# A change to a kernel

A Trainium2 kernel in Tile. Each change is traced through the code before it is run; then its result is given, and at the end why.

## The inputs

From the reference program:

~~~python
D_MODEL = 1024
BATCH = 1
SEQ = 512
DEPTH = 1
DEC_BATCH = 1
DEC_SEQ = 1024
PAST_LEN = 128
D_POOL = D_MODEL // 2
D_RWKV = D_MODEL - D_POOL
POOL_WINDOWS = (2, 4, 8, 16)
N_POOL_GROUPS = len(POOL_WINDOWS)
POOL_GROUP = D_POOL // N_POOL_GROUPS
HEAD_DIM = 64
N_HEADS = D_RWKV // HEAD_DIM
R_DECAY = 64
R_AAA = 64
R_GATE = 160
N_DIR = 2
D_FF = 2816
P_RWKV = 3 * D_RWKV + N_DIR * R_DECAY + N_DIR * R_AAA + R_GATE
P_IN = D_POOL + P_RWKV
N_MOD = 9
RMS_EPS = 1e-6
GN_EPS = 64e-5
L2_EPS = 1e-12
kernel_name = "hybrid_pool_rwkv7_macaron_encoder"
_drawn_inputs = setup_inputs
def setup_inputs(seed: int = 0) -> dict:
    key = jax.random.key(seed)
    ks = iter(jax.random.split(key, 48))
    f32 = jnp.float32
    nrm = lambda shape, scale: scale * jax.random.normal(next(ks), shape, f32)
    L, D, F = DEPTH, D_MODEL, D_FF
    return {
        "x_prompt": nrm((BATCH, SEQ, D), 1.0),
        "x_sample": nrm((DEC_BATCH, DEC_SEQ, D), 1.0),
        "c_prompt": nrm((BATCH, D), 1.0),
        "c_sample": nrm((DEC_BATCH, D), 1.0),
        "ada_w": nrm((L, D, N_MOD * D), 0.5 * D ** -0.5),
        "ada_b": nrm((L, N_MOD * D), 0.01),
        "n1_pre": 1.0 + nrm((L, D), 0.05),
        "n1_post": 1.0 + nrm((L, D), 0.05),
        "f1_w1": nrm((L, D, F), D ** -0.5),
        "f1_w3": nrm((L, D, F), D ** -0.5),
        "f1_w2": nrm((L, F, D), F ** -0.5),
        "nm_pre": 1.0 + nrm((L, D), 0.05),
        "nm_post": 1.0 + nrm((L, D), 0.05),
        "w_in": nrm((L, D, P_IN), D ** -0.5),
        "shift_mu": jax.random.uniform(next(ks), (L, P_RWKV), f32),
        "pool_w": nrm((L, N_POOL_GROUPS, POOL_GROUP, POOL_GROUP), POOL_GROUP ** -0.5),
        "pool_scale": 1.0 + nrm((L, D_POOL), 0.1),
        "w0": -1.0 + nrm((L, N_DIR, D_RWKV), 0.5),
        "w2": nrm((L, N_DIR, R_DECAY, D_RWKV), R_DECAY ** -0.5),
        "a0": nrm((L, N_DIR, D_RWKV), 0.5),
        "a2": nrm((L, N_DIR, R_AAA, D_RWKV), 0.5 * R_AAA ** -0.5),
        "g2": nrm((L, R_GATE, D_RWKV), R_GATE ** -0.5),
        "k_k": 0.85 + nrm((L, D_RWKV), 0.05),
        "k_a": 1.0 + nrm((L, D_RWKV), 0.05),
        "r_k": nrm((L, D_RWKV), 0.5),
        "lnx_g": 1.0 + nrm((L, D_RWKV), 0.05),
        "lnx_b": nrm((L, D_RWKV), 0.01),
        "w_out": nrm((L, D, D), D ** -0.5),
        "n2_pre": 1.0 + nrm((L, D), 0.05),
        "n2_post": 1.0 + nrm((L, D), 0.05),
        "f2_w1": nrm((L, D, F), D ** -0.5),
        "f2_w3": nrm((L, D, F), D ** -0.5),
        "f2_w2": nrm((L, F, D), F ** -0.5),
    }
def setup_inputs(seed=0):
    import zlib
    import numpy as np
    out = dict(_drawn_inputs(seed))
    spreads = {}
    factors = {'ada_b': 4.013,
     'n1_pre': 4.813,
     'n1_post': 6.992,
     'nm_pre': 2.693,
     'nm_post': 3.946,
     'pool_scale': 13.205,
     'w2': 3.737,
     'k_k': 64.0,
     'k_a': 4.307,
     'lnx_g': 64.0,
     'lnx_b': 64.0,
     'n2_pre': 5.64,
     'n2_post': 7.981,
     'w0': 6.266}
    for name, (base, spread) in spreads.items():
        noise = np.random.default_rng([zlib.crc32(name.encode()), seed]).standard_normal(out[name].shape)
        drawn = base * np.exp(spread * noise) if base else spread * noise
        out[name] = __import__('jax').numpy.asarray(drawn.astype(out[name].dtype))
    for name, factor in factors.items():
        out[name] = (out[name] * factor).astype(out[name].dtype)
    return out
~~~

## The kernel

This version passes the check below. Parts that the changes do not touch are left out, as marked.

~~~python
import math
from contextlib import ExitStack
import concourse.bass as bass
import concourse.tile as tile
from concourse import mybir
from concourse.masks import make_identity
from concourse._compat import with_exitstack
F32 = mybir.dt.float32
F32R = mybir.dt.float32r
I32 = mybir.dt.int32
AF = mybir.ActivationFunctionType
ALU = mybir.AluOpType
PSUM = bass.MemoryType.PSUM
DRAM = bass.MemoryType.DRAM
P = 128
D = 1024
KT = D // P
DFF = 2816
NF = DFF // P
TB = 512
L = 64
NC = TB // L
DECAY_C = math.exp(-0.5)
RMS_EPS = 1e-6
GN_EPS = 64e-5
L2_EPS = 1e-12
WINDOWS = (2, 4, 8, 16)
PAD = 8
def rev(ap):
    a = [list(x) for x in ap.ap]
    st, n = a[-1]
    a[-1] = [-st, n]
    return bass.AP(tensor=ap.tensor, offset=ap.offset + st * (n - 1), ap=a)
@with_exitstack
def encoder_kernel(ctx, tc, x_prompt, x_sample, c_prompt, c_sample, ada_w, ada_b, n1_pre, n1_post,
# ... lines 36 to 39 left out
    V, S, G, T = nc.vector, nc.scalar, nc.gpsimd, nc.tensor
    ctx.enter_context(tc.manual_schedule())
    uid = [0]
    def nm(s):
        uid[0] += 1
        return f"{s}{uid[0]}"
    cp = ctx.enter_context(tc.tile_pool(name="const", bufs=1))
    mp = ctx.enter_context(tc.tile_pool(name="main", bufs=1))
    pm = ctx.enter_context(tc.tile_pool(name="pmain", bufs=1, space=PSUM))
    ps = ctx.enter_context(tc.tile_pool(name="pside", bufs=1, space=PSUM))
    dp = ctx.enter_context(tc.tile_pool(name="scratch", bufs=1, space=DRAM))
    def ct(shape, dt=F32, name="c"):
        n = nm(name)
        return cp.tile(shape, dt, name=n, tag=n)
    def dt_(shape, name="d"):
        n = nm(name)
        return dp.tile(shape, F32, name=n, tag=n)
    def mt(shape, tag, bufs, dt=F32, pool=None):
        return (pool or mp).tile(shape, dt, name=nm(tag), tag=tag, bufs=bufs)
    def pt(shape, tag, bufs, pool=None):
        return (pool or pm).tile(shape, F32, name=nm(tag), tag=tag, bufs=bufs)
    class Proc:
        def __init__(self, gen, prio):
            self.gen, self.prio, self.ready, self.cond = gen, prio, 0.0, None
    procs = []
    clock = [0.0]
    def spawn(gen, prio):
        procs.append(Proc(gen, prio))
    def run_until(stop):
        while not stop():
            for p_ in procs:
                if p_.cond is not None and p_.cond():
                    p_.cond = None
            live = [p_ for p_ in procs if p_.cond is None]
            assert live
            now = [p_ for p_ in live if p_.ready <= clock[0]]
            if now:
                p_ = min(now, key=lambda q: q.prio)
            else:
                p_ = min(live, key=lambda q: q.ready)
                clock[0] = p_.ready
            try:
                r = next(p_.gen)
            except StopIteration:
                procs.remove(p_)
                continue
            if callable(r):
                p_.cond = r
            else:
                clock[0] += r[0]
                p_.ready = clock[0] + r[1]
    flags = set()
    def has(*k):
        return lambda: all(x in flags for x in k)
    def mm(out, lhsT, rhs, start=True, stop=True):
        T.matmul(out, lhsT, rhs, start=start, stop=stop, skip_group_check=True)
    def tr(out, in_, ident_):
        T.transpose(out, in_, ident_)
# ... lines 98 to 123 left out
    for gi, w in enumerate(WINDOWS):
        for i in range(w // 2):
            G.memset(edge[:, gi, 0, i:i + 1], float(w) / float(w // 2 + i))
        for i in range(w // 2 - 1):
            G.memset(edge[:, gi, 1, i:i + 1], float(w) / float(w - 1 - i))
    sc = ct([P, KT, 2], name="silu_c")
    rowsC = mt([P, P], "sq", 2)
    def rows_in(dst, r0, ap, n):
        nc.scalar.dma_start(dst[r0:r0 + n, :], ap.rearrange("(r q) -> r q", q=P))
# ... lines 133 to 180 left out
    modT = ct([P, 72, 2], name="modT")
    coef = ct([P, 9, KT, 2], name="coef")
    def ada_finish(g):
        vec = lambda i: vA[:, 72 + 8 * i:80 + 8 * i].unsqueeze(2).to_broadcast([P, KT, 2])
        lo = modT[:, 16 * g:16 * g + 8, :]
        hi = modT[:, 16 * g + 8:16 * g + 16, :] if g < 4 else None
        pre = lambda o, m, i: V.scalar_tensor_tensor(coef[:, o], m, 1.0, vec(i), ALU.add, ALU.mult)
        post = lambda o, m, i, c: V.scalar_tensor_tensor(coef[:, o], m, c, vec(i), ALU.mult, ALU.mult)
# ... lines 189 to 203 left out
    def ada_gen(pool, groups, lag, hook=None):
        items = [(g, kt) for g in groups for kt in range(KT)]
        tiles = {}
        def load(i):
            if i < len(items):
                g, kt = items[i]
                n = 2048 if g < 4 else 1024
                t = mt([P, 2048], "ada", 3, pool=pool)
                nc.sync.dma_start(t[:, 0:n], ada_w[0, kt * P:(kt + 1) * P, g * 2048:g * 2048 + n])
                tiles[i] = t
# ... lines 214 to 216 left out
        for i, (g, kt) in enumerate(items):
            load(i + 2)
            nch = 4 if g < 4 else 2
            if kt == 0:
                po = pt([P, TB], "s0", 1, pool=ps)
            t = tiles.pop(i)
            for j in range(nch):
                mm(po[32 * j:32 * j + 2, :], sc[:, kt, :], t[:, j * TB:(j + 1) * TB],
                   start=(kt == 0), stop=(kt == KT - 1))
            if hook and i == 1:
                hook()
            yield 250 * nch, lag
            if kt == KT - 1:
                if mr is None:
                    mr = mt([P, TB], "modrow", 1, pool=pool)
# ... lines 232 to 246 left out
    class WStream:
        def __init__(self, items):
            self.items, self.raw, self.out = items, {}, {}
            self.i, self.nl, self.ns = 0, 0, 0
        def load(self, upto):
            while self.nl <= min(upto, len(self.items) - 1):
                t = mt([P, TB], "wraw", 5)
                vw, src = self.items[self.nl]
                nc.sync.dma_start(t.rearrange("p (k f) -> p k f", f=P) if vw else t, src)
                self.raw[self.nl] = t
                self.nl += 1
        def split(self, upto):
            while self.ns <= min(upto, len(self.items) - 1):
                self.load(self.ns)
                t = self.raw.pop(self.ns)
                wh = mt([P, TB], "whi", 5, F32R)
                wl = mt([P, TB], "wlo", 5, F32R)
                S.activation(wh, t, AF.Copy)
                G.tensor_tensor(wl, t, wh.bitcast(F32), ALU.subtract)
                self.out[self.ns] = (wh, wl)
                self.ns += 1
        def get(self):
            i = self.i
            self.i += 1
            self.split(i + 3)
            self.load(i + 8)
            return self.out.pop(i)
    def cols(w, c0):
        v = w[0, :, c0:c0 + P].rearrange("(k p) f -> p k f", p=P)
        return [(True, v[:, 0:4, :]), (True, v[:, 4:8, :])]
    def ffn_items(w1, w3, w2):
        up = lambda f: cols(w1, f * P) + cols(w3, f * P)
        row = lambda f, e: (False, w2[0, f * P:(f + 1) * P, e * TB:(e + 1) * TB])
        down = lambda c: [row(2 * c + i, e) for e in range(2) for i in range(2)]
        it = []
        for c in range(NF // 2 - 1):
            it += up(2 * c) + (down(c - 1) if c else []) + up(2 * c + 1)
        c = NF // 2 - 1
        return it + up(2 * c) + up(2 * c + 1) + down(c - 1) + down(c)
    zcols = [("w", 0, 2048), ("a", 0, 2176), ("g", 0, 2304), ("g2", 0, 2336)]
    for j in range(4):
        zcols += [("k", j, 1024 + j * P), ("r", j, 512 + j * P), ("v", j, 1536 + j * P)]
    zcols += [("p", j, j * P) for j in range(4)]
    NAHEAD = 5
    def z_order(ahead):
        o = [("z", c, [0]) for c in range(ahead)] + [("z", c, [1]) for c in range(ahead)]
        for c in range(ahead, len(zcols)):
            if c == max(ahead, 4):
                o.append(("g",))
            o.append(("z", c, [0, 1]))
        return o
    def z_items(order):
        return [i for x in order if x[0] == "z" for i in cols(w_in, zcols[x[1]][2])]
    zoS, zoP = z_order(NAHEAD), z_order(0)
    o_items = [i for j in range(KT) for i in cols(w_out, j * P)]
    F1, F2 = ffn_items(f1_w1, f1_w3, f1_w2), ffn_items(f2_w1, f2_w3, f2_w2)
    ws = WStream(F1 + F1 + z_items(zoS) + F1 + z_items(zoP) + o_items + F2 + o_items + o_items + F2 + F2)
    held = set()
    def take(k):
        yield lambda: k not in held
        held.add(k)
    def give(k):
        held.remove(k)
    def rsqrt(x, n, tag="ry", bufs=2):
        t = mt([P, 16], "rt", 2)
        y = mt([P, 16], tag, bufs)
        V.tensor_scalar(t[:, 0:n].bitcast(I32), x.bitcast(I32), 1, None, op0=ALU.logical_shift_right)
        V.tensor_scalar(y[:, 0:n].bitcast(I32), t[:, 0:n].bitcast(I32), -1, 0x5F3759DF, op0=ALU.mult, op1=ALU.add)
        for _ in range(4):
            V.scalar_tensor_tensor(t[:, 0:n], y[:, 0:n], -0.5, x, ALU.mult, ALU.mult)
            V.tensor_tensor(t[:, 0:n], t[:, 0:n], y[:, 0:n], ALU.mult)
            V.scalar_tensor_tensor(y[:, 0:n], t[:, 0:n], 1.5, y[:, 0:n], ALU.add, ALU.mult)
        return y[:, 0:n]
    class Sumsq:
        def __init__(self):
            self.acc = self.pend = None
        def add(self, ap):
            self.flush()
            if self.acc is None:
                self.acc = mt([P, TB], "acc", 1)
                S.activation(self.acc, ap, AF.Square)
            else:
                self.pend = mt([P, TB], "ss", 1)
                S.activation(self.pend, ap, AF.Square)
        def flush(self):
            if self.pend is not None:
                V.tensor_tensor(self.acc, self.acc, self.pend, ALU.add)
                self.pend = None
        def finish(self):
            self.flush()
            pr = pt([P, TB], "y", 2)
            for j in range(4):
                mm(pr[:, j:j + 1], self.acc[:, j * P:(j + 1) * P], ones_col)
            ms = mt([P, 16], "ms", 2)
            V.tensor_scalar(ms[:, 0:4], pr[:, 0:4], 1.0 / D, RMS_EPS, op0=ALU.mult, op1=ALU.add)
            self.r = rsqrt(ms[:, 0:4], 4, "rstat", 6)
    def bcast(r):
        pb = pt([P, TB], "y", 2)
        for j in range(4):
            tr(pb[:, j * P:(j + 1) * P], r[:, j:j + 1].to_broadcast([P, P]), ident)
        rb = mt([P, TB], "rb", 1)
        S.activation(rb, pb, AF.Copy)
        return rb
    NB = 3
    GROUP = (1, 1, 0)
    xs = [dt_([KT, P, TB], "xs") for _ in range(NB)]
    XIN = (x_sample[0, 0:TB, :], x_sample[0, TB:2 * TB, :], x_prompt[0])
    YOUT = (y_sample[0, 0:TB, :], y_sample[0, TB:2 * TB, :], y_prompt[0])
    stats, hbuf, ybuf = {}, {}, {}
    tailp = []
    zq = []
    def xload(src, kt):
        t = mt([P, TB], "xk", 3)
        nc.scalar.dma_start(t, src[kt])
        return t
    def xget_of(src):
        nxt = {kt: xload(src, kt) for kt in range(2)}
        def get(kt):
            if kt + 2 < KT:
                nxt[kt + 2] = xload(src, kt + 2)
            return nxt.pop(kt)
        return get
    def h_tiles(key, pool=None):
        hbuf[key] = (mt([P, KT, TB], "hh", 1, F32R, pool), mt([P, KT, TB], "hl", 1, F32R, pool))
        return hbuf[key]
    def prenorm(key, stat, xget, ci, g, pool=None, fast=False):
        yield from take("norm")
        if xget is None:
            xget = xget_of(xs[key[1]])
        rb = bcast(stat)
        yield 440, 1500
        hh, hl = h_tiles(key, pool)
        yield from take("sq")
        prev = None
        for kt in range(KT + 1):
            if kt < KT:
                t = mt([P, TB], "sq", 2)
                V.tensor_tensor(t, xget(kt), rb, ALU.mult)
                S.activation(t, t, AF.Identity, bias=coef[:, ci + 1, kt, g:g + 1], scale=coef[:, ci, kt, g:g + 1])
                S.activation(hh[:, kt, :], t, AF.Copy)
            if kt:
                V.tensor_tensor(hl[:, kt - 1, :], prev, hh[:, kt - 1, :].bitcast(F32), ALU.subtract)
            prev = t
            yield 0, 1300
        give("sq")
        give("norm")
        flags.add(key)
    def xin_gen(b, pool, keep=None):
        acc = mt([P, TB], "xacc", 1, pool=pool)
        def load(tt):
            xt = mt([P, D], "xst", 2, pool=pool)
            nc.sync.dma_start(xt, XIN[b][tt * P:(tt + 1) * P, :])
            return xt
        nxt = load(0)
        yield 0, 6000
        for tt in range(4):
            xt, nxt = nxt, (load(tt + 1) if tt < 3 else None)
            tsl = slice(tt * P, (tt + 1) * P)
            for hf in range(2):
                px = pt([P, TB], "sM", 2, pool=ps)
                for k4 in range(4):
                    kt = hf * 4 + k4
                    tr(px[:, k4 * P:(k4 + 1) * P], xt[:, kt * P:(kt + 1) * P], ident)
                if keep is not None:
                    xo = keep[:, hf * 4:hf * 4 + 4, tsl]
                else:
                    xo = mt([P, 4, P], "xk", 3)
                S.activation(xo, px.rearrange("p (k t) -> p k t", t=P), AF.Copy)
                nc.scalar.dma_start(xs[b][hf * 4:hf * 4 + 4, :, tsl].rearrange("k p t -> p k t"), xo)
                sq = mt([P, 4, P], "xsq", 1, pool=pool)
                V.tensor_tensor(sq, xo, xo, ALU.mult)
                V.tensor_tensor(sq[:, 0:2, :], sq[:, 0:2, :], sq[:, 2:4, :], ALU.add)
                if hf == 0:
                    V.tensor_tensor(acc[:, tsl], sq[:, 0, :], sq[:, 1, :], ALU.add)
                else:
                    V.tensor_tensor(sq[:, 0, :], sq[:, 0, :], sq[:, 1, :], ALU.add)
                    V.tensor_tensor(acc[:, tsl], acc[:, tsl], sq[:, 0, :], ALU.add)
                yield 440, 1500
        sq = Sumsq()
        sq.acc = acc
        sq.finish()
        stats[("x1", b)] = sq.r
        yield 20, 2000
        flags.add(("x1", b))
    def mm3(out, w, h, sl, first, last):
        (wh, wl), (hh, hl) = w, h
        mm(out, wh[:, sl], hh, start=first, stop=False)
        mm(out, wh[:, sl], hl, start=False, stop=False)
        mm(out, wl[:, sl], hh, start=False, stop=last)
    def dense(out, w, h):
        for kt in range(KT):
            if kt % 4 == 0:
                w_ = ws.get() if w is None else w[kt // 4]
            q = (kt % 4) * P
            mm3(out, w_, (h[0][:, kt, :], h[1][:, kt, :]), slice(q, q + P), kt == 0, kt == KT - 1)
            yield 650, 0
    def post_gen(b, stage, y, sq, ci, last=False):
        g = GROUP[b]
        yield from take("norm")
        xget = xget_of(xs[b])
        sq.finish()
        yield 20, 2200
        rb = bcast(sq.r)
        yield 440, 1300
        sq2 = Sumsq()
        for kt in range(KT):
            xk = xget(kt)
            V.tensor_tensor(y[:, kt, :], y[:, kt, :], rb, ALU.mult)
            V.scalar_tensor_tensor(y[:, kt, :], y[:, kt, :], coef[:, ci, kt, g:g + 1], xk, ALU.mult, ALU.add)
            if not last:
                sq2.add(y[:, kt, :])
                nc.scalar.dma_start(xs[b][kt], y[:, kt, :])
                yield 0, 1900
            else:
                yield 0, 1400
                px = pt([P, TB], "y", 2)
                for tt in range(4):
                    tr(px[:, tt * P:(tt + 1) * P], y[:, kt, tt * P:(tt + 1) * P], ident)
                xt = mt([P, 4, P], "rb2", 2, pool=tailp[0]) if tailp else mt([P, 4, P], "s", 1)
                S.activation(xt.rearrange("p t f -> p (t f)"), px, AF.Copy)
                nc.sync.dma_start(YOUT[b][:, kt * P:(kt + 1) * P].rearrange("(t p) f -> p t f", p=P), xt)
                yield 440, 0
        if last:
            pass
        else:
            yield 0, 1500
            sq2.finish()
            stats[(stage, b)] = sq2.r
            yield 20, 1500
        give("acc")
        give("norm")
        flags.add((stage, b))
    def ffn_gen(b, which, key, on_h_free=None, ypool=None):
        yield has(key)
        yield lambda: not zq and "zfin" not in held
        hh, hl = hbuf[key]
        y = None
        gt = {}
        def uv(f):
            pu = pt([P, TB], "u", 1)
            yield from dense(pu, None, (hh, hl))
            s = mt([P, TB], "s", 1)
            S.activation(s, pu, AF.Silu)
            pv_ = pt([P, TB], "v", 1)
            yield from dense(pv_, None, (hh, hl))
            V.tensor_tensor(s, s, pv_, ALU.mult)
            gh = mt([P, TB], "gh", 4, F32R)
            gl = mt([P, TB], "gl", 4, F32R)
            S.activation(gh, s, AF.Copy)
            V.tensor_tensor(gl, s, gh.bitcast(F32), ALU.subtract)
            gt[f] = (gh, gl)
        sq = Sumsq()
        def yacc(c):
            nonlocal y
            if c == 0:
                y = mt([P, KT, TB], "y", 1, pool=ypool)
            for d in range(KT):
                if d % 4 == 0:
                    wa = ws.get()
                    wb = ws.get()
                py = pt([P, TB], "y", 2)
                sl = slice((d % 4) * P, (d % 4) * P + P)
                mm3(py, wa, gt[2 * c], sl, True, False)
                mm3(py, wb, gt[2 * c + 1], sl, False, True)
                if c == 0:
                    S.activation(y[:, d, :], py, AF.Copy)
                else:
                    V.tensor_tensor(y[:, d, :], y[:, d, :], py, ALU.add)
                if c == NF // 2 - 1:
                    sq.add(y[:, d, :])
                yield 1300, 0
            del gt[2 * c], gt[2 * c + 1]
        NCH = NF // 2
        for c in range(NCH):
            yield from uv(2 * c)
            if c and c < NCH - 1:
                yield from yacc(c - 1)
            yield from uv(2 * c + 1)
        if on_h_free:
            on_h_free()
        yield from yacc(NCH - 2)
        yield from take("acc")
        yield from yacc(NCH - 1)
        ybuf[(which, b)] = y
        spawn(post_gen(b, "x%d" % (2 if which == 1 else 4), y, sq, 2 if which == 1 else 8, last=(which == 2)), 1)
    GT = (TB, 2 * TB)
    zs = [{k: dt_([n, P, GT[g]], f"z{k}{g}") for k, n in
           (("r", 4), ("k", 4), ("v", 4), ("kk", 4), ("w", 1), ("a", 1), ("g", 4))} for g in range(2)]
    ms_ = [dt_([KT, P, TB], f"m{b}") for b in range(NB)]
    def z_tags(zp):
        if zp is None:
            return {"zraw": ("gh", 4), "zout": ("gl", 4), "zsum": ("gl", 4), "zsq": ("acc", 1)}
        return {"zraw": ("zraw", NAHEAD), "zout": ("zout", 3), "zsum": ("zsum", 2), "zsq": ("zsq", 1)}
    def z_finish(g, blocks, kind, j, zt, zw_, gt):
        TT = GT[g]
        NTT = TT // P
        Z = zs[g]
        mid = zt[:, PAD:PAD + TT] if kind != "gw" else None
        if kind == "p":
            w_ = WINDOWS[j]
            cur = zt
            lo, hi = 0, TT + 2 * PAD
            for lev in range(j + 1):
                nx = zw_("zsum")
                a_, b_ = (-1, 0) if lev == 0 else (-(1 << (lev - 1)), 1 << (lev - 1))
                lo, hi = lo - a_, hi - b_
                V.tensor_tensor(nx[:, lo:hi], cur[:, lo + a_:hi + a_], cur[:, lo + b_:hi + b_], ALU.add)
                cur = nx
            V.tensor_tensor(cur[:, PAD:PAD + w_ // 2], cur[:, PAD:PAD + w_ // 2], edge[:, j, 0, 0:w_ // 2], ALU.mult)
            if w_ > 2:
                e = w_ // 2 - 1
                V.tensor_tensor(cur[:, PAD + TT - e:PAD + TT], cur[:, PAD + TT - e:PAD + TT],
                                edge[:, j, 1, 0:e], ALU.mult)
            V.scalar_tensor_tensor(mid, cur[:, PAD:PAD + TT], 1.0 / w_, mid, ALU.mult, ALU.subtract)
            yield 0, 2500
            for i, b in enumerate(blocks):
# ... lines 563 to 567 left out
                yield 860, 300
            return
        if kind == "gw":
            for jj in range(4):
                for i, b in enumerate(blocks):
                    pg = pt([P, TB], "y", 2)
                    sl = slice(jj * P, (jj + 1) * P)
                    ts = slice(i * TB, (i + 1) * TB)
                    mm(pg, gt["w"][:, 0, sl], gt["g"][:, ts], stop=False)
                    mm(pg, gt["w"][96:128, 1, sl], gt["g2"][96:128, ts], start=False)
                    o = mt([P, TB], "s", 1)
                    S.activation(o, pg, AF.Copy)
                    nc.sync.dma_start(Z["g"][jj][:, ts], o)
                    yield 1700, 300
            return
        mi = {"r": j, "k": 4 + j, "v": 8 + j, "w": 12, "a": 13, "g": 14}.get(kind)
        zo = zw_("zout")
        out = zo[:, 0:TT]
        pr = slice(96, 128) if kind == "g2" else slice(0, P)
        mcol1, mcolh = (g2mu1[96:128, 0:1], g2muh[96:128, 0:1]) if kind == "g2" else \
            (mu1[:, mi:mi + 1], muh[:, mi:mi + 1])
        sh_ = zw_("zsum")[:, 0:TT]
        V.tensor_tensor(sh_[pr], zt[pr, PAD - 1:PAD + TT - 1], zt[pr, PAD + 1:PAD + TT + 1], ALU.add)
        S.activation(out[pr], mid[pr], AF.Copy, scale=mcol1)
# ... lines 592 to 602 left out
        if kind == "k":
            kr = zw_("zsum")[:, 0:TT]
            S.activation(kr, out, AF.Copy, scale=kkv[:, j:j + 1])
            sq = zw_("zsq")
            S.activation(sq[:, 0:TT], kr, AF.Square)
            yield 0, 2500
            pr_ = pt([P, TB], "y", 2)
            for tt in range(NTT):
                mm(pr_[:, 2 * tt:2 * tt + 2], sq[:, tt * P:(tt + 1) * P], bones2)
            ss = mt([P, 16], "ms", 2)
            V.tensor_scalar(ss[:, 0:2 * NTT], pr_[:, 0:2 * NTT], L2_EPS * L2_EPS, None, op0=ALU.max)
            r_ = rsqrt(ss[:, 0:2 * NTT], 2 * NTT)
            rbc = sq[:, 0:TT]
            V.tensor_copy(rbc.rearrange("p (t h f) -> p t h f", h=2, f=64),
# ... lines 617 to 626 left out
    def zfin_gen(g):
        while True:
            yield lambda: bool(zq)
            held.add("zfin")
            f = zq[0]
            if f is None:
                zq.pop(0)
                held.discard("zfin")
                flags.add(("z", g))
                return
            yield from f
            zq.pop(0)
            held.discard("zfin")
    def z_gen(g, order, blocks, keys, zp, on_h_free=None):
        TT = GT[g]
        tags = z_tags(zp)
        zw_ = lambda tag: mt([P, TT + 2 * PAD], *tags[tag], pool=zp)
        raw, gt = {}, {}
        spawn(zfin_gen(g), 1)
        nraw = tags["zraw"][1]
        last = len(order) - 1
        for oi, x in enumerate(order):
            if x[0] != "z":
                gt["w"] = mt([P, KT, TB], "y", 1)
                nc.sync.dma_start(gt["w"][:, 0, :], g2[0, 0:P, :])
                nc.sync.dma_start(gt["w"][96:128, 1, :], g2[0, P:P + 32, :])
# ... lines 653 to 656 left out
            todo = [i for i in x[2] if i < len(blocks)]
            if not todo:
                continue
            w = None if len(todo) == 1 else [ws.get(), ws.get()]
            if x[1] not in raw:
                yield lambda: len(zq) <= max(1, nraw - 2)
                zt = raw[x[1]] = zw_("zraw")
                G.memset(zt[:, 0:PAD], 0.0)
                G.memset(zt[:, PAD + TT:TT + 2 * PAD], 0.0)
            zt = raw[x[1]]
            for i in todo:
                yield has(keys[i])
                pz = pt([P, TB], "u" if (x[1] + i) % 2 == 0 else "v", 1)
                yield from dense(pz, w, hbuf[keys[i]])
                S.activation(zt[:, PAD + i * TB:PAD + (i + 1) * TB], pz, AF.Copy)
            if oi == last and on_h_free:
                on_h_free()
            if todo[-1] == len(blocks) - 1:
                zq.append(z_finish(g, blocks, kind, j, zt, zw_, gt))
        zq.append(None)
    class ScanBufs:
        def __init__(self, sp):
            self.sp = sp
            f = lambda shape, n: sp.tile(shape, F32, name=nm(n), tag=n, bufs=1)
            self.AR = f([P, 2, 2, 4, 2, L], "AR")
            self.BKt = f([P, 2, 2, 4, P], "BKt")
            self.UV = f([P, 2, 2, 4, 2, L], "UV")
            self.MM = f([P, 32, 2, L], "MM")
            self.NXG = f([P, 32, 32], "NXG")
            self.iw = f([P, 2 * P], "iw")
            self.SBD = f([P, 2, P], "SBD")
            self.Pt = f([P, 2, 4, L + 1], "Pt")
            self.PL = f([P, 2, 2, 2, 4], "PL")
            self.bank = [ps.tile([P, TB], F32, name=nm("sb"), tag=f"s{d}", bufs=1) for d in range(2)]
            G.memset(self.SBD, 0.0)
            G.memset(self.Pt, 1.0)
            self.yT, self.bq = {}, {}
    GL = 4 * L
    def st_(sb, shape, tag, bufs=1):
        return sb.sp.tile(shape, F32, name=nm(tag), tag=tag, bufs=bufs)
    def cview(ap):
        a = [list(x) for x in ap.ap]
        s_, n_ = a[-1]
        return bass.AP(tensor=ap.tensor, offset=ap.offset, ap=a[:-1] + [[s_ * L, n_ // L], [s_, L]])
    def scan_prep(sb, g):
        nblk = GT[g] // GL
        nh = nblk // 2
        Z = zs[g]
        AR, BKt, UV, MM, Pt, PL = sb.AR, sb.BKt, sb.UV, sb.MM, sb.Pt, sb.PL
        XG, NX = sb.NXG[0:64], sb.NXG[64:128]
        rd = (lambda ap: ap, rev)
        groups = [(p, hf, gi) for p in range(4) for hf in range(nh) for gi in range(2)]
        def load(n):
            if n >= len(groups):
                return None
            p, hf, gi = groups[n]
            ld = {}
# ... lines 714 to 727 left out
            nc.sync.dma_start(ld["vin"], Z["v"][p][:, toks[1]])
            return ld
        yield has(("z", g))
        ld = load(0)
        yield 0, 4000
        flat = lambda x: x.rearrange("p d l -> p (d l)")
        for n, (p, hf, gi) in enumerate(groups):
# ... lines 735 to 768 left out
            BK = st_(sb, [P, 4, 2, L], "BK")
            def bk(d):
                V.scalar_tensor_tensor(BK[:, :, 0, :], cview(rd[d](ta[:, d, :])), 0.5, cview(rd[d](pinv[:, d, :])),
                                       ALU.mult, ALU.mult)
                V.tensor_tensor(BK[:, :, 1, :], cview(rd[d](kd[:, d, :])), cview(rd[d](pinv[:, d, :])), ALU.mult)
            bk(0)
            for d in range(2):
                q = sb.bq[p][:, blks[d] * GL:(blks[d] + 1) * GL]
                if t >= nh:
                    tq = ta[:, 0, :]
                    V.scalar_tensor_tensor(tq, kd[:, d, :], rkv[:, p:p + 1], ld["r"][:, d, :], ALU.mult, ALU.mult)
                    G.tensor_tensor(q, q, tq, ALU.add)
                else:
                    V.scalar_tensor_tensor(q, kd[:, d, :], rkv[:, p:p + 1], ld["r"][:, d, :], ALU.mult, ALU.mult)
            yield 0, 2000
# ... lines 784 to 852 left out
    def scan_state(sb, g, d):
# ... lines 854 to 858 left out
        for p in range(4):
            for hf in range(nh):
                m = p * nh + hf
                for c8 in range(8):
# ... lines 863 to 867 left out
                    us = [gi * 16 + d * 8 + h * 4 + c for h in range(2)]
                    if not zero:
                        mm(Wp, AR[:, gi, d, c, 0, :], SBD[:, d, :], stop=False)
                    for h in range(2):
                        mm(Wp[:, h * L:(h + 1) * L], MM[64:128, us[h], 0, :], UV[64:128, gi, d, c, h, :], start=zero)
                    wsb = sb.iw[0:64, d * P:(d + 1) * P]
                    S.activation(wsb, Wp, AF.Copy)
                    if not zero and not lastc:
                        s0p = st_(sb, [P, P], f"s0p{d}")
                        G.tensor_scalar(s0p, SBD[:, d, :], PL[:, m % 2, gi, d, c:c + 1], 0.0, op0=ALU.mult, op1=ALU.add)
                    yield (270 if zero else 480), 700
                    for h in range(2):
                        mm(Up[:, h * L:(h + 1) * L], MM[0:64, us[h], 0, :], wsb[:, h * L:(h + 1) * L])
                    S.activation(UV[0:64, gi, d, c].rearrange("p h f -> p (h f)"), Up, AF.Copy)
                    yield 240, 700
                    if not lastc:
                        for h in range(2):
                            hs_ = slice(64 * h, 64 * h + 64)
                            mm(bank[hs_, 0:L], BKt[:, gi, d, c, hs_], UV[:, gi, d, c, h, :])
                    yo = 256 + c * L
                    if not zero:
                        mm(bank[:, yo:yo + L], SBD[:, d, :], AR[:, gi, d, c, 1, :], stop=False)
                    for h in range(2):
                        mm(bank[64 * h:64 * h + 64, yo:yo + L], UV[:, gi, d, c, h, :], MM[:, us[h], 1, :], start=zero)
                    if not lastc:
                        for h in range(2):
                            hs_ = slice(64 * h, 64 * h + 64)
                            pl_ = PL[hs_, m % 2, gi, d, c:c + 1]
                            if zero:
                                V.tensor_scalar(SBD[hs_, d, hs_], bank[hs_, 0:L], pl_, None, op0=ALU.mult)
                            else:
                                V.scalar_tensor_tensor(SBD[hs_, d, hs_], bank[hs_, 0:L], pl_, s0p[hs_, hs_],
                                                       ALU.mult, ALU.add)
                    if c == 3:
                        t = 2 * hf + gi
                        gb = t if d == 0 else nblk - 1 - t
                        if t == 0 and (g, p) not in sb.yT:
                            if p >= 1:
                                yield has(("post", g, p - 1))
                            if (g, p) not in sb.yT:
                                sb.yT[g, p] = st_(sb, [P, GT[g]], "yT")
                        o = sb.yT[g, p][:, gb * GL:(gb + 1) * GL]
                        if d == 1:
                            o = rev(o)
                        if t >= nh:
                            V.tensor_tensor(o, o, bank[:, 256:512], ALU.add)
                        else:
                            S.activation(o, bank[:, 256:512], AF.Copy)
                        flags.add(("st", g, m, gi, d))
                    yield 700, 900
    def scan_post(sb, g):
        nblk = GT[g] // GL
        nh = nblk // 2
        Z = zs[g]
        for p in range(4):
            for t in range(nh, nblk):
                m = p * nh + t // 2
                yield has(("st", g, m, t % 2, 0), ("st", g, m, t % 2, 1))
                for gb in (t, nblk - 1 - t):
# ... lines 927 to 956 left out
                    G.tensor_tensor(y, y, vt, ALU.add)
                    G.tensor_tensor(y, y, gt_, ALU.mult)
                    b, o = (2, gb * GL) if g == 0 else (gb // 2, (gb % 2) * GL)
                    nc.sync.dma_start(ms_[b][4 + p][:, o:o + GL], y)
                    yield 220, 1500
            flags.add(("post", g, p))
        flags.add(("m", g))
    def mload_gen(b, key, pool=None):
        yield has(("m", GROUP[b]))
        yield from take("norm")
        hh, hl = h_tiles(key, pool)
        xget = xget_of(ms_[b])
        for kt in range(KT):
            t = xget(kt)
            S.activation(hh[:, kt, :], t, AF.Copy)
            V.tensor_tensor(hl[:, kt, :], t, hh[:, kt, :].bitcast(F32), ALU.subtract)
            yield 0, 800
        give("norm")
        flags.add(key)
    def wout_gen(b, key, on_h_free=None, ypool=None):
        yield has(key)
        yield from take("acc")
        y = None
        sq = Sumsq()
        for j in range(KT):
            pz = pt([P, TB], "u" if j % 2 == 0 else "v", 1)
            yield from dense(pz, None, hbuf[key])
            if y is None:
                y = mt([P, KT, TB], "y", 1, pool=ypool)
            S.activation(y[:, j, :], pz, AF.Copy)
            sq.add(y[:, j, :])
        if on_h_free:
            on_h_free()
        ybuf[(0, b)] = y
        spawn(post_gen(b, "x3", y, sq, 5), 1)
    def seq(*gens):
        for f in gens:
            yield from f()
    def then(cond, fn):
        yield cond
        yield from fn()
    def ysrc(which, b):
        y = ybuf[(which, b)]
        return lambda kt: y[:, kt, :]
    with tc.tile_pool(name="early", bufs=1, reuse_waits="tile") as ep:
        with tc.tile_pool(name="ada", bufs=1, reuse_waits="tile") as ap:
            xy = mt([P, KT, TB], "y", 1)
            spawn(xin_gen(0, ap, xy), 1)
            spawn(ada_gen(ap, [0], 0, vectors), 2)
            run_until(has(("x1", 0), ("ada", 0)))
            spawn(then(has(("x1", 0)), lambda: prenorm(("h1", 0), stats[("x1", 0)], lambda kt: xy[:, kt, :], 0, 1,
                                                       None, True)), 0)
            def mainA():
                spawn(seq(lambda: ada_gen(ap, [1, 2, 3, 4], 5000), lambda: xin_gen(1, ap),
                          lambda: prenorm(("h1", 1), stats[("x1", 1)], None, 0, 1, ep),
                          lambda: xin_gen(2, ap)), 2)
                yield from ffn_gen(0, 1, ("h1", 0))
                spawn(then(has(("x2", 0)), lambda: prenorm(("hm", 0), stats[("x2", 0)], None, 3, 1)), 1)
                yield from ffn_gen(1, 1, ("h1", 1))
                flags.add("A")
            spawn(mainA(), 3)
            run_until(has("A", ("x1", 2)))
        with tc.tile_pool(name="zpool", bufs=1, reuse_waits="tile") as zp:
            spawn(then(has(("x2", 1)), lambda: prenorm(("hm", 1), stats[("x2", 1)], ysrc(1, 1), 3, 1, ep, True)), 0)
            def free_z():
                spawn(prenorm(("h1", 2), stats[("x1", 2)], None, 0, 0, None, True), 1)
            def mainB():
                yield from z_gen(1, zoS, [0, 1], [("hm", 0), ("hm", 1)], zp, free_z)
                flags.add("B")
            spawn(mainB(), 3)
            run_until(has("B", ("z", 1)))
    with tc.tile_pool(name="late", bufs=1, reuse_waits="tile") as lp:
        sb = ScanBufs(lp)
        def scans(g):
            spawn(scan_state(sb, g, 0), 0)
            spawn(scan_state(sb, g, 1), 0)
            spawn(scan_post(sb, g), 1)
            spawn(scan_prep(sb, g), 2)
        def mainC():
            yield from ffn_gen(2, 1, ("h1", 2))
            spawn(then(has(("x2", 2)), lambda: prenorm(("hm", 2), stats[("x2", 2)], ysrc(1, 2), 3, 0)), 1)
            yield from z_gen(0, zoP, [2], [("hm", 2)], None)
            spawn(mload_gen(0, ("m", 0, "h")), 1)
            yield from wout_gen(0, ("m", 0, "h"))
            spawn(then(has(("x3", 0)), lambda: prenorm(("h2", 0), stats[("x3", 0)], ysrc(0, 0), 6, 1)), 1)
            yield from ffn_gen(0, 2, ("h2", 0), lambda: spawn(mload_gen(1, ("m", 1, "h")), 1))
            flags.add("D")
        scans(1)
        spawn(mainC(), 3)
        run_until(has(("m", 1)))
        scans(0)
        run_until(has(("m", 0)))
    with tc.tile_pool(name="tail", bufs=1, reuse_waits="tile") as tp:
        tailp.append(tp)
        def mainE():
            yield has("D")
            spawn(mload_gen(2, ("m", 2, "h"), tp), 1)
            yield from wout_gen(1, ("m", 1, "h"))
            spawn(then(has(("x3", 1)), lambda: prenorm(("h2", 1), stats[("x3", 1)], ysrc(0, 1), 6, 1)), 1)
            yield from wout_gen(2, ("m", 2, "h"), None, tp)
            spawn(then(has(("x3", 2)), lambda: prenorm(("h2", 2), stats[("x3", 2)], ysrc(0, 2), 6, 0, tp)), 1)
            yield from ffn_gen(1, 2, ("h2", 1))
            yield from ffn_gen(2, 2, ("h2", 2), None, tp)
        spawn(mainE(), 3)
        run_until(lambda: not procs)
_INS = ['x_prompt', 'x_sample', 'c_prompt', 'c_sample', 'ada_w', 'ada_b', 'n1_pre', 'n1_post', 'f1_w1', 'f1_w3',
        'f1_w2', 'nm_pre', 'nm_post', 'w_in', 'shift_mu', 'pool_w', 'pool_scale', 'w0', 'w2', 'a0', 'a2', 'g2',
        'k_k', 'k_a', 'r_k', 'lnx_g', 'lnx_b', 'w_out', 'n2_pre', 'n2_post', 'f2_w1', 'f2_w3', 'f2_w2']
_OUTS = [((1, 512, 1024), 'float32'), ((1, 1024, 1024), 'float32')]
def kernel(**inputs):
    import numpy as _np
    import concourse.bacc as _bacc
    import concourse.tile as _tile
    from concourse import mybir as _mybir
    from concourse.bass_utils import run_bass_kernel_spmd as _run
    nc = _bacc.Bacc("TRN2", target_bir_lowering=False, num_devices=1)
    arrays, args = {}, []
    for name in _INS:
        a = _np.ascontiguousarray(inputs[name])
        arrays[f"in_{name}_dram"] = a
        args.append(nc.dram_tensor(f"in_{name}_dram", a.shape, _mybir.dt.from_np(a.dtype), kind="ExternalInput").ap())
    for i, (shape, dtype) in enumerate(_OUTS):
        dt = _mybir.dt.from_np(_np.dtype(dtype))
        args.append(nc.dram_tensor(f"out_{i}_dram", shape, dt, kind="ExternalOutput").ap())
    with _tile.TileContext(nc) as tc:
        encoder_kernel(tc, *args)
    r = _run(nc, [arrays], core_ids=[0])
    return tuple(r.results[0][f"out_{i}_dram"] for i in range(len(_OUTS)))
~~~

## The check

Each version is built for the chip and then run in the instruction-level simulator with its race detector on. The run must end, and the outputs must be finite and agree with the reference within bounds. A version can fail by a data race, a semaphore race, a deadlock, NaN or inf, wrong values, a read of memory that it has not written, or a refusal by the build. The simulator fills memory that was never written with NaN and refuses most reads of bytes that still belong to an earlier tile. Tile gives a tile its slot at its first write; tiles of one tag take their slots in the order in which the code first writes them, while other ready work may be reordered; a deadlock over slots is found when the kernel is built. The race detector takes semaphore waits and drains, with what follows from them, as order. Queue order serves between TensorE's matmuls and transposes, except in the row-tile case below; on another engine it does not order a compute instruction's write after an earlier compute instruction's read, whatever the distance. It also counts as data races, when nothing orders them, two engines on one PSUM bank and 32-partition quadrant, reads included; two matmuls from different row tiles of one tiling mode into one bank and quadrant; and two Pool instructions in which different Q7 cores both read or both write the same 16 partitions, the cores being counted from each operand's start partition. A wait on an engine's compute instruction covers its earlier compute instructions. Most reads of SBUF or PSUM bytes last written under another tensor's name are refused, padding included.

## Change 1, to the kernel above

~~~diff
--- before.py
+++ after.py
@@ -307,26 +307,33 @@
         held.add(k)
     def give(k):
         held.remove(k)
+    def take_acc():
+        free = lambda: [k for k in range(2 if tailp else 1) if ("acc", k) not in held]
+        yield lambda: bool(free())
+        k = free()[0]
+        held.add(("acc", k))
+        return k
     def rsqrt(x, n, tag="ry", bufs=2):
         t = mt([P, 16], "rt", 2)
         y = mt([P, 16], tag, bufs)
         V.tensor_scalar(t[:, 0:n].bitcast(I32), x.bitcast(I32), 1, None, op0=ALU.logical_shift_right)
         V.tensor_scalar(y[:, 0:n].bitcast(I32), t[:, 0:n].bitcast(I32), -1, 0x5F3759DF, op0=ALU.mult, op1=ALU.add)
-        for _ in range(4):
+        for _ in range(3):
             V.scalar_tensor_tensor(t[:, 0:n], y[:, 0:n], -0.5, x, ALU.mult, ALU.mult)
             V.tensor_tensor(t[:, 0:n], t[:, 0:n], y[:, 0:n], ALU.mult)
             V.scalar_tensor_tensor(y[:, 0:n], t[:, 0:n], 1.5, y[:, 0:n], ALU.add, ALU.mult)
         return y[:, 0:n]
     class Sumsq:
-        def __init__(self):
+        def __init__(self, k=0):
             self.acc = self.pend = None
+            self.k, self.pool = k, tailp[0] if k else mp
         def add(self, ap):
             self.flush()
             if self.acc is None:
-                self.acc = mt([P, TB], "acc", 1)
+                self.acc = mt([P, TB], "acc%d" % self.k, 1, pool=self.pool)
                 S.activation(self.acc, ap, AF.Square)
             else:
-                self.pend = mt([P, TB], "ss", 1)
+                self.pend = mt([P, TB], "ss%d" % self.k, 1, pool=self.pool)
                 S.activation(self.pend, ap, AF.Square)
         def flush(self):
             if self.pend is not None:
@@ -426,7 +433,7 @@
         sq.acc = acc
         sq.finish()
         stats[("x1", b)] = sq.r
-        yield 20, 2000
+        yield 20, 3000
         flags.add(("x1", b))
     def mm3(out, w, h, sl, first, last):
         (wh, wl), (hh, hl) = w, h
@@ -444,11 +451,12 @@
         g = GROUP[b]
         yield from take("norm")
         xget = xget_of(xs[b])
+        yield 0, 2400
         sq.finish()
-        yield 20, 2200
+        yield 20, 3800
         rb = bcast(sq.r)
         yield 440, 1300
-        sq2 = Sumsq()
+        sq2 = Sumsq(sq.k)
         for kt in range(KT):
             xk = xget(kt)
             V.tensor_tensor(y[:, kt, :], y[:, kt, :], rb, ALU.mult)
@@ -469,11 +477,11 @@
         if last:
             pass
         else:
-            yield 0, 1500
+            yield 0, 2400
             sq2.finish()
             stats[(stage, b)] = sq2.r
-            yield 20, 1500
-        give("acc")
+            yield 20, 3000
+        give(("acc", sq.k))
         give("norm")
         flags.add((stage, b))
     def ffn_gen(b, which, key, on_h_free=None, ypool=None):
@@ -495,7 +503,7 @@
             S.activation(gh, s, AF.Copy)
             V.tensor_tensor(gl, s, gh.bitcast(F32), ALU.subtract)
             gt[f] = (gh, gl)
-        sq = Sumsq()
+        sq = None
         def yacc(c):
             nonlocal y
             if c == 0:
@@ -525,7 +533,7 @@
         if on_h_free:
             on_h_free()
         yield from yacc(NCH - 2)
-        yield from take("acc")
+        sq = Sumsq((yield from take_acc()))
         yield from yacc(NCH - 1)
         ybuf[(which, b)] = y
         spawn(post_gen(b, "x%d" % (2 if which == 1 else 4), y, sq, 2 if which == 1 else 8, last=(which == 2)), 1)
@@ -535,7 +543,7 @@
     ms_ = [dt_([KT, P, TB], f"m{b}") for b in range(NB)]
     def z_tags(zp):
         if zp is None:
-            return {"zraw": ("gh", 4), "zout": ("gl", 4), "zsum": ("gl", 4), "zsq": ("acc", 1)}
+            return {"zraw": ("gh", 4), "zout": ("gl", 4), "zsum": ("gl", 4), "zsq": ("acc0", 1)}
         return {"zraw": ("zraw", NAHEAD), "zout": ("zout", 3), "zsum": ("zsum", 2), "zsq": ("zsq", 1)}
     def z_finish(g, blocks, kind, j, zt, zw_, gt):
         TT = GT[g]
@@ -975,9 +983,8 @@
         flags.add(key)
     def wout_gen(b, key, on_h_free=None, ypool=None):
         yield has(key)
-        yield from take("acc")
+        sq = Sumsq((yield from take_acc()))
         y = None
-        sq = Sumsq()
         for j in range(KT):
             pz = pt([P, TB], "u" if j % 2 == 0 else "v", 1)
             yield from dense(pz, None, hbuf[key])
~~~

### Trace

**Step 1. The hunks, in order.**
- `take_acc` is new. It hands out ("acc",0), or one of ("acc",0) and ("acc",1) once `tailp` is filled.
- `rsqrt` goes from 4 to 3 refinements; tags `rt` and `ry` are unchanged.
- `Sumsq` takes k. Its tags become `acc0`/`ss0` in `mp`, or `acc1`/`ss1` in the tail pool, each [128,512] F32 (2 KiB per partition).
- `xin_gen` has its last delay changed from 2000 to 3000.
- `post_gen` has longer delays, `Sumsq(sq.k)`, and `give(("acc", sq.k))`.
- `ffn_gen` starts with `sq = None` and builds the Sumsq after `yield from yacc(NCH - 2)`.
- `z_tags` maps `zsq` to `acc0`.
- `wout_gen` calls `take_acc` instead of `take("acc")`.

**Step 2. The token's Python.** Could `free()[0]` meet an empty list? `run_until` clears every true cond at once, so two waiters could both pass. The printed callers are `ffn_gen` and `wout_gen`, which run only inside mainA, mainC and mainE. mainE begins with `yield has("D")`, and mainC sets "D" as its last act, so there is one taker at a time. `return k` in a generator feeds `yield from` properly. `held.remove(("acc", k))` matches the tuple that was added.

**Step 3. `sq = None`.** `yacc` reads `sq` as a closure variable, only at `if c == NF // 2 - 1: sq.add(...)`, c = 10. The new line `sq = Sumsq((yield from take_acc()))` stands before `yacc(NCH - 1)`, which is that same c = 10. The earlier trips, c = 0 to 9, do not touch it.

**Step 4. rsqrt.** The seed constant gives a relative error of about 3.4e-2. Each refinement gives about 1.5·e²: 1.8e-3, then 4.6e-6, then about 3e-11, below fp32 rounding. Rounding of the integer seed in the fp32 ALU shifts it by tens of ulps, which changes nothing. Three passes suffice.

**Step 5. Tags `acc0`, `ss0`, and the pool.** `self.pool = tailp[0] if k else mp`: k = 1 only arises when `tailp` is non-empty, so the index is valid. `xin_gen` assigns its own `xacc` to `sq.acc` and then calls `finish`, with `pend` None. `zsq` keeps sharing the slot with Sumsq under its new name. The two new tail tiles are 4 KiB, and no total can be formed from the printed code.

**Step 6. What the old token guarded besides `acc`.** Before, `take("acc")` in `wout_gen` stopped until `post_gen` reached `give("acc")`, its end. `post_gen` works in place on `y`, a tile of `mt([P, KT, TB], "y", 1, pool=ypool)`: one slot of tag "y" in `mp` when `ypool` is None. So the old token also kept the next `wout_gen` from opening a new "y" while a post step still used the old one. Does any use of the second token pair with the same "y" slot?

**Step 7. Where the tail begins.** `tailp.append(tp)` runs after `run_until(has(("m", 0)))`. Clock cost of mainC after z: `wout_gen` takes 8·8·650 = 41.6k, and `ffn_gen(0, 2)` takes 22·2·8·650 = 229k plus 11·8·1300 = 114k. The group-0 scan has 4·1·8 = 32 chunks per direction, each 1420 of clock and 2300 of latency, so roughly 120k to 200k with contention; it starts once ("z",0) and ("m",1) are set. By this estimate the tail opens while `ffn_gen(0, 2)` is still running. That call takes ("acc",0), then spawns `post_gen(0, ..., last=True)` on its `y`, main pool, and "D" is set at once.

**Step 8. The first trip of mainE.** `mload_gen(1)` was spawned by `on_h_free` before two `yacc` passes (20.8k of clock). It needs 8·800 of delay, so ("m",1,"h") is set. `wout_gen(1, ("m", 1, "h"))` calls `take_acc`: ("acc",0) is held by post 0 and `tailp` has one entry, so it returns k = 1 without waiting.

Its first `dense` is 8 yields of 650, so 5200 of clock. Then `y = mt([P, KT, TB], "y", 1, pool=ypool)` with `ypool` None, and `S.activation(y[:, j, :], pz, AF.Copy)` is emitted.

Over the same span post 0 takes norm, yields 2400, emits `sq.finish()`, and yields 20 and 3800. It is ready again near 6200, beyond 5200. So at the first write of the new "y", post 0 has not yet emitted `bcast` or any `V.tensor_tensor(y[:, kt, :], y[:, kt, :], rb, ALU.mult)`. Even with generous error, the eight last-stage trips need 8·1840 more, and the new write lands before them.

**Step 9. What the slot then does.** "y" has one slot. The old tile's release depends on all of its accessors, including post 0's eight scalings and its transposes, all emitted after the new tile's first write. The new `S.activation` therefore waits for the release.

Post 0 needs `rb`, written by `S.activation(rb, pb, AF.Copy)`, on the same ScalarE and later in code order. `tc.manual_schedule()` keeps ScalarE's instructions in the order written, so the copy of `rb` cannot pass the blocked write. ScalarE waits for the release, the release waits for VectorE's scaling, the scaling waits for `rb`, and `rb` waits behind ScalarE's blocked write. That is a cycle.

Could the scheduler hoist post 0's work above the blocked write? `ctx.enter_context(tc.manual_schedule())` is in force and the code's generators set the order, so a hoist is not something to count on.

**Step 10. The other overlaps of the second token.** `wout_gen(2, ..., None, tp)` uses "y" in the tail pool, so it is apart from post 1's main "y". `ffn_gen(1, 2)` opens main "y" only in its first `yacc`, after three `uv` calls (31k), by which time post 1 has ended. `ffn_gen(2, 2)` uses the tail "y" again, last read by prenorm ("h2",2), whose flag it waits for. Norm: post 2 is spawned 41.6k after wout 2 starts, while post 1 needs about 28k, so both are not waiting for norm at the same release. These overlaps close.

**Step 11. Forecast.** Arithmetic, closure and token bookkeeping hold. The one fault found is that the widened token lets `wout_gen(1)` write main tag "y" ahead of post 0's accesses to the old tile in the single slot, closing a ScalarE/VectorE cycle that the build should report. The lines left out of the scan and z generators affect only the timing estimate of Step 7. A deadlock over slots is expected.

Verdict before the run: it deadlocks (chance of passing: 13 in 100).

### Result

The version deadlocked.

~~~text
DeadlockException: Deadlock detected!
Tile y4471_24319 (needed by I-24320, InstActivation from kernel.py::993) is waiting for a slot of tag 'y' of pool 'main' (bufs=1); all of that tag's slots are held by y3708_19999.
Tile wraw4476_24328 (needed by I-24329, InstDMACopy from kernel.py::255) is waiting for a slot of tag 'wraw' of pool 'main' (bufs=5); all of that tag's slots are held by wraw4435_24157, wraw4446_24205, wraw4449_24211, wraw4463_24266, wraw4470_24305.
If the tiles on a line above must be live at the same time, raise bufs= for their tag or give some of them another tag.
  line 1088, in kernel: with _tile.TileContext(nc) as tc:
~~~

## Trying a fix

Steps 8 and 9 found it. y4471, needed by I-24320 on ScalarE, is the tile of `wout_gen(1)`; y3708 is post 0's, holding the only main "y" slot. The wraw4476 line likely follows from it. The repair must separate these two y tiles while keeping both acc tokens.

~~~diff
--- before.py
+++ after.py
@@ -1059,10 +1059,10 @@
             yield has("D")
             spawn(mload_gen(2, ("m", 2, "h"), tp), 1)
-            yield from wout_gen(1, ("m", 1, "h"))
+            yield from wout_gen(1, ("m", 1, "h"), None, tp)
             spawn(then(has(("x3", 1)), lambda: prenorm(("h2", 1), stats[("x3", 1)], ysrc(0, 1), 6, 1)), 1)
-            yield from wout_gen(2, ("m", 2, "h"), None, tp)
+            yield from wout_gen(2, ("m", 2, "h"))
             spawn(then(has(("x3", 2)), lambda: prenorm(("h2", 2), stats[("x3", 2)], ysrc(0, 2), 6, 0, tp)), 1)
-            yield from ffn_gen(1, 2, ("h2", 1))
-            yield from ffn_gen(2, 2, ("h2", 2), None, tp)
+            yield from ffn_gen(1, 2, ("h2", 1), None, tp)
+            yield from ffn_gen(2, 2, ("h2", 2))
         spawn(mainE(), 3)
         run_until(lambda: not procs)
~~~

`wout_gen(1)` now writes the tail "y". `wout_gen(2)` takes the main one after ("m",2,"h"), whose loader should get norm only after post 0 gives it. Each later FFN reuses the y whose prenorm flag it awaits. The pool tags and sizes stay equal. The risks are a fault that the deadlock hid, such as one in the left-out code, or a norm collision from shifted times. Chance of passing: 85 in 100.

The patched version passed the check.

The pass confirms that moving call 1's `y` to the tail pool removes the deadlock, and that no second fault hid behind it. It does not prove the predicted norm order, nor each swapped line alone, and the patched version was not run on a chip. The patch cures the fault and keeps both acc tokens and the early start of `wout_gen(1)`. It adds no guard: `take_acc` still does not cover `y`, so call 2's main `y` rests on the generators' order.

## Why change 1 failed

The rule is the check's own: tiles of one tag are first written in code order, and a tile gets its slot at that write. So, with one slot, the new tile's first write waits for every access to the old tile. An access that stands later in the code is safe only if it waits neither for that write nor for work queued behind it; to have every access stand before the write is the sure way. `take("acc")`, held until `give("acc")` at the end of `post_gen`, kept that order before the change, although its name speaks of another tile.

On a chip. The build stops while the instructions are being ordered, so no program exists and nothing reaches a chip.

The trace in hindsight. The forecast was right, by the right cause. Step 6 asked what else the old token guarded; Step 8 decided it with 5200 against "near 6200", and the comparison holds. Step 4's figures are only rounded loosely: 1.5·(1.8e-3)² is 4.9e-6, while 3.4e-2 carried without rounding gives 1.7e-3 and then 4.5e-6; three passes suffice either way.

Step 7 was an estimate with scan lines left out, and Step 9 left open whether the scheduler would hoist post 0's work. The result settles what mattered in both: the write of `wout_gen(1)` met an occupied `y` slot, and no hoist freed it. It does not show that the tail opened while `ffn_gen(0, 2)` was still running. The `rb` link of Step 9's cycle is likely, since the message does not name it.

Step 10's statement that `ffn_gen(1, 2)` opens its `y` after post 1 has ended holds, since it also waits for ("h2", 1), which follows post 1. The patched version passed, so three refinements in `rsqrt` stay within the bounds.

To carry over. When a change splits or widens a token so that a stage may start sooner, list every single-slot tile the old token also kept apart, and compare the new stage's first write of each with the old stage's last access in code order.
